# A change to a kernel

A Trainium2 kernel in raw Bass. Each change is traced through the code before it is run; then its result is given, and at the end why.

## The inputs

From the reference program:

~~~python
D_MODEL = 1024
BATCH = 1
SEQ = 256
DEPTH = 2
DEC_BATCH = 1
DEC_SEQ = 64
PAST_LEN = 512
CHUNK = 64
SUB_CHUNK = 16
N_SUB = CHUNK // SUB_CHUNK
N_EVEN = (DEPTH + 1) // 2
N_ODD = DEPTH // 2
RWKV_HEADS = 8
RWKV_HEAD_DIM = 64
RWKV_DIM = RWKV_HEADS * RWKV_HEAD_DIM
DECAY_LORA = 64
AAA_LORA = 64
GATE_LORA = 128
RWKV_PROJ = 3 * RWKV_DIM + DECAY_LORA + AAA_LORA + GATE_LORA
RWKV_SPLITS = (RWKV_DIM, 2 * RWKV_DIM, 3 * RWKV_DIM, 3 * RWKV_DIM + DECAY_LORA, 3 * RWKV_DIM + DECAY_LORA + AAA_LORA)
RWKV_GN_EPS = RWKV_HEAD_DIM * 1e-5
DECAY_SCALE = 0.6065306597126334
GLA_HEADS = 4
GLA_DK = 64
GLA_DV = 128
GLA_KDIM = GLA_HEADS * GLA_DK
GLA_VDIM = GLA_HEADS * GLA_DV
GLA_GATE_RANK = 16
GLA_TAU = 16.0
GLA_PROJ = 2 * GLA_KDIM + GLA_VDIM + GLA_GATE_RANK + GLA_VDIM
GLA_SPLITS = (GLA_KDIM, 2 * GLA_KDIM, 2 * GLA_KDIM + GLA_VDIM, 2 * GLA_KDIM + GLA_VDIM + GLA_GATE_RANK)
P_AB = RWKV_PROJ + GLA_PROJ
MIX_AB = RWKV_DIM + GLA_VDIM
HGRN_HEADS = 8
D_FF = 2816
~~~

The reference program's inputs, by name, type and shape:

~~~text
x_prompt: float32 [1, 256, 1024]
x_sample: float32 [1, 64, 1024]
state_rwkv: float32 [1, 1, 8, 64, 64]
cache_rwkv_shift: float32 [1, 1, 1792]
state_gla: float32 [1, 1, 4, 64, 128]
state_hgrn: float32 [1, 1, 8, 128, 128]
w_in_ab: float32 [1, 1024, 3344]
rwkv_mu: float32 [1, 1792]
rwkv_w0: float32 [1, 512]
rwkv_w_up: float32 [1, 64, 512]
rwkv_a0: float32 [1, 512]
rwkv_a_up: float32 [1, 64, 512]
rwkv_g_up: float32 [1, 128, 512]
rwkv_k_k: float32 [1, 512]
rwkv_k_a: float32 [1, 512]
rwkv_r_k: float32 [1, 8, 64]
rwkv_gn_w: float32 [1, 512]
rwkv_gn_b: float32 [1, 512]
gla_gate_up: float32 [1, 16, 256]
gla_gate_b: float32 [1, 256]
gla_norm_w: float32 [1, 128]
w_out_ab: float32 [1, 1024, 1024]
ln_ab_g: float32 [1, 1024]
ln_ab_b: float32 [1, 1024]
ffn_w1: float32 [1, 1024, 2816]
ffn_w3: float32 [1, 1024, 2816]
ffn_w2: float32 [1, 2816, 1024]
ln_ffn_g: float32 [1, 1024]
ln_ffn_b: float32 [1, 1024]
w_in_c: float32 [1, 1024, 4096]
hgrn_lb: float32 [2, 1024]
hgrn_norm_w: float32 [1, 128]
w_out_c: float32 [1, 1024, 1024]
ln_c_g: float32 [1, 1024]
ln_c_b: float32 [1, 1024]
moe_router: float32 [1, 1024, 8]
moe_w1: float32 [1, 8, 1024, 2816]
moe_w3: float32 [1, 8, 1024, 2816]
moe_w2: float32 [1, 8, 2816, 1024]
ln_moe_g: float32 [1, 1024]
ln_moe_b: float32 [1, 1024]
~~~

## The kernel

This version passes the check below. Parts that the changes do not touch are left out, as marked.

~~~python
import numpy as np
from contextlib import ExitStack
import concourse.bass as bass
from concourse import mybir
F32 = mybir.dt.float32
F32R = mybir.dt.float32r
I32 = mybir.dt.int32
ALU = mybir.AluOpType
ACT = mybir.ActivationFunctionType
AX = mybir.AxisListType
P = 128
D = 1024
KC = D // P
T_PROMPT, T_SAMPLE = 256, 64
T = T_PROMPT + T_SAMPLE
C = 64
NCH = T // C
N_PROMPT_CH = T_PROMPT // C
LEVELS = 6
TILES = [(0, 128), (128, 128), (256, 64)]
RH, RN = 8, 64
RDIM = RH * RN
RF = RDIM // P
# ... lines 24 to 27 left out
GH, GDK, GDV = 4, 64, 128
# ... lines 29 to 34 left out
HH, HD = 8, 128
FF = 2816
FC = FF // P
NE = 8
ALPHA = 4.0 ** 0.25
NORM_EPS = 1e-5
SC = 256
# ... lines 42 to 45 left out
BLK = 128
# ... lines 47 to 51 left out
MAX_BLOCKS = -(-T // BLK)
NX = NE * (MAX_BLOCKS - 1)
def mixed_trunk(nc, ins, outs):
    ctx = ExitStack()
    with ctx:
# ... lines 57 to 61 left out
        ident = sb("ident", [P, P])
        ones = sb("ones", [P, P])
        bdones = sb("bdones", [P, P])
        utri = sb("utri", [P, P])
# ... lines 66 to 69 left out
        slots = sb("slots", [P, BLK])
        vec = sb("vec", [P, 160])
# ... lines 72 to 74 left out
        xT = sb("xT", [P, KC, T])
        arena_words = 45760
        with nc.sbuf_tensor("arena", [P, arena_words], F32) as arena:
# ... lines 78 to 80 left out
        MIX0 = 26268
        HID_PART = FC // 2
        with ExitStack() as dense:
# ... lines 84 to 89 left out
            in_hi = dsb("in_hi", [P, KC, T])
# ... lines 91 to 109 left out
            def take(self, n):
                o = self.at
                self.at += n
                assert self.at <= self.end, (self.at, self.end)
                return arena[:, o:o + n]
# ... lines 115 to 120 left out
        XS = tok(r.take(RPC * T), RPC)
        aT = tok(r.take(RF * T), RF)
        bT = tok(r.take(RF * T), RF)
        kkT = tok(r.take(RF * T), RF)
        PRC = r.take(RF * 2 * T).rearrange("p (f a t) -> p f a t", f=RF, a=2)
        QT = tok(r.take(RF * T), RF)
        KT = tok(r.take(RF * T), RF)
        GT = tok(r.take(RF * T), RF)
# ... lines 129 to 133 left out
        oT = tok(r.take(8 * T), 8)
# ... lines 135 to 143 left out
        vrow = early.take(2 * P).rearrange("p (a n) -> p a n", a=2)
# ... lines 145 to 150 left out
        TV = m.take(2 * RDIM).rearrange("p (b n) -> p b n", b=2)
        TQ = m.take(2 * RDIM).rearrange("p (b n) -> p b n", b=2)
        TK = m.take(2 * RDIM).rearrange("p (b n) -> p b n", b=2)
# ... lines 154 to 165 left out
        def attention_buffers(reg, F, heads, width, share=False):
# ... lines 167 to 176 left out
        gla = attention_buffers(Region(mix0, dense_top), 2, GH, 2 * GDV)
        gla.update(F=2, heads=GH, q=gq, k=gk, v=gv, b=gla_b, O=oT[:, 4:8, :], sq=lw, gate=gog,
                   name="gla", vdim=GDV)
# ... lines 180 to 183 left out
        sq = tok(arena[:, NORM0 + KC * T:HID0], KC)
        h_ = Region(0, MIX0)
        hq = tok(h_.take(HH * T), HH)
        hf = tok(h_.take(HH * T), HH)
        hi = tok(h_.take(HH * T), HH)
# ... lines 189 to 194 stand in the diff
        xtok = e_.take(3 * D).rearrange("p (i n) -> p i n", i=3)
        acc = tok(e_.take(KC * T), KC)
        sq2 = tok(e_.take(KC * T), KC)
        pick = e_.take(3 * BLK).rearrange("p (i n) -> p i n", i=3)
        pickw = e_.take(3 * BLK).rearrange("p (i n) -> p i n", i=3)
# ... lines 200 to 204 left out
        compact = e_.take(NX * NX).rearrange("p (j c) -> p j c", j=NX)
# ... lines 206 to 211 left out
        mean = sb("mean", [P, T])
        lbw = sb("lbw", [P, 8, HH])
        eps_gn = sb("eps_gn", [P, 1])
        eps_norm = sb("eps_norm", [P, 1])
# ... lines 216 to 222 left out
        cnt = sb("cnt", [P, NE])
        cand = sb("cand", [P, 8, NX])
        extra_i = sb("extra_i", [P, 2, NX], I32)
        bases = sb("bases", [P, NX])
        n_extra = sb("n_extra", [P, 4], I32)
        V, vloads, at = {}, [], [0, 0]
# ... lines 229 to 244 left out
        for n in ("hgrn_lb", "hgrn_norm_w", "ln_c_g", "ln_c_b", "ln_moe_g", "ln_moe_b"):
            vector(n, rows_of(ins[n]), 1)
        def vcol(name, j=0):
            return vec[:, V[name] + j:V[name] + j + 1]
        names = {}
# ... lines 250 to 257 stand in the diff
        for stage, each in (("res", KC), ("ln_full", 2), ("centered", KC), ("sq", KC), ("std", 1), ("scaled", KC), ("ln", KC)):
# ... lines 259 to 270 stand in the diff
                names[name] = sem(name)
            return names[name]
        def at_count(name, value=1):
            return S(name), shared.get(name, (name, 0))[1] + value
# ... lines 275 to 278 left out
        AB_COLS = [i * SC for i in range(RPROJ // SC)] + [G0, G0 + GK, G0 + 2 * GK, G0 + 2 * GK + SC, GO0, GO0 + SC]
# ... lines 280 to 298 left out
        AB_T, OUT_T = 0, len(AB_COLS)
        FFN_T = OUT_T + D // SC
        W2_T = FFN_T + 2 * STRIPS
        INC_T = W2_T + 3 * (D // SC)
        OUTC_T = INC_T + 4 * D // SC
# ... lines 304 to 308 left out
        def bc(ap, axis, n):
            shape = list(ap.shape)
            return ap.unsqueeze(axis).to_broadcast(shape[:axis] + [n] + shape[axis:])
        def chunk(c):
            return slice(c * C, (c + 1) * C)
# ... lines 314 to 322 left out
        IN_C_FIRST = 11
# ... lines 324 to 337 left out
        where = {}
        @block.tensor
        def _(pe):
            turn = [0]
            owner = [None] * 8
            def take(name, taken, value):
                k = turn[0] % 8
                turn[0] += 1
                if owner[k]:
                    pe.wait_ge(*at_count(owner[k][0], owner[k][1]))
                owner[k] = (taken, value)
                where[name] = bank[k]
                return bank[k]
# ... lines 351 to 358 left out
            def dense_pair(i, stage, name, j0, full, taken):
                two = [take((name, j0 + j), taken, j0 + j + 1) for j in range(2)]
                for h in range(2):
                    w_ = weights(2 * i + h)
                    for j in range(2):
                        for k in range(4 * h, 4 * h + 4):
                            if j == 0 and j0 == 0:
                                pe.wait_ge(*at_count("in_lo", KC * stage + k + 1))
                            mm = product(two[j], w_, k - 4 * h, j, in_hi[:, k, :], in_lo[:, k, :], k == 0, k == KC - 1)
                        if h == 1:
                            mm.then_inc(S(full), 1)
# ... lines 370 to 388 stand in the diff
            for n in range(3 * RF):
                f = n % RF
                w = (wup, aup, gup)[n // RF]
                b = take(("lora", n), "lora_done", n + 1)
                pe.matmul(b[:, 0:T], w[:, f * P:(f + 1) * P], XS[:, 13 if n >= 2 * RF else 12, :],
                          start=True, stop=True).then_inc(S("lora_full"), 1)
            dense_pair(AB_T + 8, 0, "ab", 16, "ab_full", "ab_done")
            for g in range(2):
                b = take(("last", g), "last_rows", g + 1)
                pe.transpose(b[0:RPC, 0:P], last[:, g, :], ident[:, :]).then_inc(S("last_full"), 1)
            dense_pair(AB_T + 9, 0, "ab", 18, "ab_full", "ab_done")
            pe.wait_ge(*at_count("kk_squares", 1))
            for f in range(RF):
                b = take(("kk", f), "kk_norm", f + 1)
                pe.matmul(b[:, 0:T], bdones[:, :], KT[:, f, :], start=True, stop=True).then_inc(S("kk_full"), 1)
# ... lines 404 to 524 left out
            def attention(a, between=None):
                n_, F, NH = a["name"], a["F"], a["heads"]
                pars = NH // F
                W = P // pars
                banks = max(1, pars)
                for lv in range(LEVELS + 1):
                    pe.wait_ge(*at_count(n_ + "_z", lv + 1))
                    zb = (a["Z"], a["KD"])[lv % 2]
                    for c in range(NCH):
                        for par in range(pars):
# ... lines 535 to 537 left out
                            for f in range(F):
                                left, right = (a["k"], a["q"]) if lv == 0 else (zb, zb)
                                mm = pe.matmul(b[0:C, f * C:(f + 1) * C], left[rows, f, chunk(c)],
                                               right[rows, f, chunk(c)], start=(f == 0), stop=(f == F - 1),
                                               skip_group_check=True)
                            mm.then_inc(S(n_ + "_sc_full"), 1)
                    if between:
                        between(lv)
# ... lines 546 to 555 stand in the diff
                            tv += 1
                            for k in range(m_):
                                mm = pe.transpose(b[0:C, k * P:(k + 1) * P], src[:, k0 + k, chunk(c)], ident[:, :])
# ... lines 559 to 561 left out
                    b = take((n_, "o", c), n_ + "_o", c + 1)
                    for hh in range(NH):
                        f, par = hh // pars, hh % pars
                        pe.matmul(b[:, hh * C:(hh + 1) * C], a["S"][:, g, f, par * P:(par + 1) * P],
                                  a["Z"][:, f, chunk(c)], start=(hh == 0), stop=False, skip_group_check=True)
# ... lines 567 to 573 stand in the diff
                    per = 4 // pars
                    for k0 in range(0, F, per):
                        i = c * (F // min(per, F)) + k0 // per
                        b = take((n_, "ds", i), n_ + "_s", c + 1)
# ... lines 578 to 584 stand in the diff
                for hh in range(NH):
                    b = take((n_, "rms", hh), n_ + "_rms", hh + 1)
                    pe.matmul(b[:, 0:T], ones[:, :], a["sq"][:, hh, :], start=True, stop=True)\
# ... lines 588 to 607 left out
            for i in range(D // SC):
                two = [take(("w2", 2 * i + j), "ffn_res", 2 * i + j + 1) for j in range(2)]
                for gi, (r0, n) in enumerate(W2_GROUPS):
                    for h in range(2):
# ... lines 612 to 623 left out
                        elif gi < len(W2_GROUPS) - 1:
                            mm.then_inc(S("w2_part_used"), 1)
            layer_norm("ffn")
            def in_c(i):
# ... lines 628 to 635 stand in the diff
            pe.wait_ge(*at_count("c_ln", KC))
            for i, (t0, n) in enumerate(TILES):
                for k0 in (0, 4):
# ... lines 639 to 675 left out
            def expert_block(n, e, j_extra):
                later = not isinstance(n, int)
# ... lines 678 to 751 left out
        def _(dve):
            chain = [0]
            def link(ins_):
                chain[0] += 1
                ins_.then_inc(S("dve_chain"), 1)
                dve.wait_ge(S("dve_chain"), chain[0])
            def dense_rest(i):
                for m_ in (2 * i, 2 * i + 1):
                    dve.wait_ge(*at_count("dense_hi", m_ + 1))
                    src, words = half_of(m_)
                    dve.tensor_tensor(wd_lo[:, m_ % DENSE_UNITS, 0:words], src, wd_hi[:, m_ % DENSE_UNITS, 0:words],
# ... lines 763 to 774 stand in the diff
            link(dve.tensor_tensor(lbw[:, 0, :], l0, lbw[:, 6, :], ALU.subtract))
            dve.tensor_tensor(lbw[:, 1, :], l1, lbw[:, 6, :], ALU.subtract).then_inc(S("lb_in"), 1)
            dve.wait_ge(*at_count("lb_exp"))
            link(dve.tensor_tensor(lbw[:, 7, :], lbw[:, 2, :], lbw[:, 6, :], ALU.add))
            link(dve.reciprocal(lbw[:, 5, :], lbw[:, 7, :]))
# ... lines 780 to 783 left out
            dve.tensor_copy(PR[:, :, T_PROMPT + 1:T_PROMPT + 2].rearrange("p f a -> p (f a)"),
                            vec[:, V["shift"]:V["shift"] + RPC]).then_inc(S("shift_row"), 1)
            dve.wait_ge(*at_count("shift_row"))
            for f in range(RPC):
# ... lines 788 to 795 left out
                dve.scalar_tensor_tensor(XS[:, f, T_PROMPT:T], XS[:, f, T_PROMPT:T], vcol("mu", f),
                                         PR[:, f, T_PROMPT + 2:T + 2], ALU.mult, ALU.add).then_inc(S("xs"), 1)
# ... lines 798 to 809 left out
            for f in range(RF):
                ins_ = dve.tensor_scalar(kkT[:, f, :], XS[:, 4 + f, :], vcol("rwkv_k_k", f), None, ALU.mult)
            link(ins_)
            dve.tensor_tensor(KT, kkT, kkT, ALU.mult).then_inc(S("kk_squares"), 1)
# ... lines 814 to 829 stand in the diff
            dve.tensor_tensor(PRC[:, :, 0, :], s2, kkT, ALU.mult).then_inc(S("bonus_in"), 1)
            dve.tensor_tensor(PRC[:, :, 1, :], s1, XS[:, 0:4, :], ALU.mult)
            dve.tensor_copy(dC[:, :, :], s1.rearrange("p f (c t) -> p f c t", c=NCH)[:, :, :, C - 1])
            dve.tensor_tensor(QT, QT, lw, ALU.mult)
            dve.tensor_tensor(KT, KT, lw, ALU.mult).then_inc(S("rwkv_ready"), 1)
# ... lines 835 to 929 left out
            dve.tensor_tensor(oT[:, 0:RF, :], oT[:, 0:RF, :], GT, ALU.mult).then_inc(S("rwkv_out"), 1)
# ... lines 931 to 935 left out
            def attention(a, between=None):
                n_, F, NH = a["name"], a["F"], a["heads"]
                pars = NH // F
# ... lines 939 to 945 left out
                def select(lv):
                    for c in range(NCH):
                        for par in range(pars):
                            i = lv * NCH * pars + c * pars + par
                            dve.wait_ge(*at_count(n_ + "_sc_full", i + 1))
                            src = where[n_, "sc", i][0:C, 0:F * C].rearrange("p (f t) -> p f t", f=F)
                            dst = a["Sc"][0:C, c, par * F:(par + 1) * F, :]
                            if lv == 0:
                                ins_ = dve.tensor_tensor(dst, src, bc(ident[0:C, 0:C], 1, F), ALU.mult)
                            else:
                                dve.wait_ge(*at_count(n_ + "_sc", i + 1 - NCH * pars))
                                ins_ = dve.copy_predicated(dst, bc(upper[:, lv - 1, :].bitcast(I32), 1, F), src)
# ... lines 958 to 988 left out
                dve.tensor_tensor(a["KD"], a["KD"], a["k"], ALU.mult).then_inc(S(n_ + "_qk"), 1)
                dve.wait_ge(*at_count(n_ + "_qk"))
                dve.wait_ge(*at_count(n_ + "_state_in", 16 * pars))
                per = min(4 // pars, F)
                for c in range(NCH):
# ... lines 994 to 996 left out
                    for k0 in range(0, F, per):
# ... lines 998 to 1000 left out
                        for k in range(per):
                            f = k0 + k
                            for par in range(pars):
                                rows = slice(W * par, W * par + W)
                                st = a["S"][rows, g, f, par * P:(par + 1) * P]
                                up = dve.scalar_tensor_tensor(st, st, ends[rows, f, c:c + 1],
# ... lines 1007 to 1017 stand in the diff
                for k in range(KC):
                    dve.scalar_tensor_tensor(r_[:, k, :], where[n_, "sum"][:, 0:T], -1.0 / D, r_[:, k, :], ALU.mult, ALU.add)\
# ... lines 1020 to 1026 stand in the diff
            def residual(full, taken, name, next_tiles):
                for j in range(KC):
                    for i in next_tiles[j]:
                        dense_rest(i)
                    dve.wait_ge(*at_count(full, j + 1))
                    dve.scalar_tensor_tensor(res[:, j, :], xT[:, j, :], ALPHA, where[name, j][:, 0:T],
                                             ALU.mult, ALU.add).then_inc(S(taken), 1)
                dve.wait_ge(*at_count(taken, KC))
            log_sigmoid(gla, gla["b"], gla["KD"])
            dve.tensor_scalar(gla["Z"], gla["KD"], 1.0 / GLA_TAU, None, ALU.mult).then_inc(S("gla_z"), 1)
# ... lines 1037 to 1064 left out
            for k in range(HH):
                ins_ = dve.tensor_scalar(hgrn["Z"][:, k, :], hgrn["KD"][:, k, :], lbw[:, 4, k:k + 1], None, ALU.add)
            ins_.then_inc(S("hgrn_gap"), 1)
            dve.wait_ge(*at_count("hgrn_gap"))
            link(dve.tensor_scalar(hgrn["KD"], hgrn["Z"], 0.0, None, ALU.max))
# ... lines 1070 to 1073 left out
            for k in range(HH):
                dve.tensor_scalar(hgrn["Z"][:, k, :], hgrn["Z"][:, k, :], lbw[:, 3, k:k + 1], 0.0, ALU.add, ALU.min)
                ins_ = dve.tensor_scalar(hf[:, k, :], hf[:, k, :], lbw[:, 5, k:k + 1], None, ALU.mult)
            ins_.then_inc(S("hgrn_z"), 1)
# ... lines 1078 to 1080 left out
            attention(hgrn, lambda lv: dense_rest(INC_T + IN_C_FIRST + lv) if IN_C_FIRST + lv <= 4 * KC // 2 else None)
            input_rest(4, hq)
            residual("out_c_full", "c_res", "out_c", ahead(OUTC_T + 1, 1, KC - 2))
            layer_norm("c", "ln_c_g")
# ... lines 1085 to 1092 stand in the diff
            dve.wait_ge(*at_count("logits_done", 3))
            sel, pr_, wp = rt[:, 0], rt[:, 1], rt[:, 2]
            t3 = rt[:, 3, :, 0:1].rearrange("p i a -> p (i a)")
# ... lines 1096 to 1119 left out
            dve.tensor_scalar(rt[:, 6], sel, -1.0, 1e6, ALU.add, ALU.mult).then_inc(S("chosen"), 1)
            dve.wait_ge(*at_count("chosen"))
            for i in range(3):
                dve.wait_ge(*at_count("pos_full", i + 1))
                dve.tensor_tensor(pos[:, :, i:i + 1].rearrange("p e a -> p (e a)"), where["pos", i][:, 0:NE],
                                  rt[:, 6, i, :], ALU.add).then_inc(S("pos_done"), 1)
# ... lines 1126 to 1144 stand in the diff
                   .then_inc(S("e_lo"), 1)
            def add_rows(n, k, b):
                dve.wait_ge(S("e_scatter"), KC * (n - 1) + k + 1)
                dve.tensor_tensor(acc[:, k, :], acc[:, k, :], b[:, 0:T], ALU.add).then_inc(S("e_added"), 1)
            def expert_block(n, e, j_extra):
                later = not isinstance(n, int)
# ... lines 1151 to 1160 left out
                for i in range(3):
                    ins_ = dve.tensor_scalar(pick[:, i, :], slots[:, :], cur[:, i:i + 1], None, ALU.is_equal)
                ins_.then_inc(S("e_map"), 1)
                dve.wait_ge(S("e_map"), n + 1)
                for i in range(3):
                    ins_ = dve.tensor_scalar(pickw[:, i, :], pick[:, i, :], wcur[:, i:i + 1], None, ALU.mult)
# ... lines 1167 to 1179 left out
                for half in range(2):
                    dve.wait_ge(S("e_rows_hi"), n * 2 + half + 1)
                    dve.tensor_tensor(xe_lo[:, 4 * half:4 * half + 4, :], E_SCR[half][:, :].rearrange("p (k n) -> p k n", k=4),
                                      xe_hi[:, 4 * half:4 * half + 4, :], ALU.subtract).then_inc(S("e_rows"), 1)
# ... lines 1184 to 1189 left out
                for s in range(1, STRIPS):
# ... lines 1191 to 1193 left out
                    weight_rest(n, 6 * s + 4)
                    weight_rest(n, 6 * s + 5)
                    hidden(s)
# ... lines 1197 to 1202 stand in the diff
            def last_rows(n):
                for k in range(KC):
                    add_rows(n, k, bank[k % 4])
# ... lines 1206 to 1209 left out
        def _(act):
            chain = [0]
            def link(ins_):
                chain[0] += 1
                ins_.then_inc(S("act_chain"), 1)
                act.wait_ge(S("act_chain"), chain[0])
            def dense_rounded(i):
                act.wait_ge(*at_count(f"tile_in{i % DENSE_RING}", 16 * (i // DENSE_RING + 1)))
                for m_ in (2 * i, 2 * i + 1):
                    before = m_ - DENSE_UNITS
                    if before >= 0 and before % 2 == 0:
                        act.wait_ge(*at_count("dense_half", before // 2 + 1))
                    elif before >= 0:
# ... lines 1223 to 1243 stand in the diff
            act.wait_ge(*at_count("lb_sum", 1))
            act.activation(lbw[:, 7, :], lbw[:, 7, :], ACT.Ln).then_inc(S("lb_ln"), 1)
# ... lines 1246 to 1248 left out
            def projected(i):
                for j in (2 * i, 2 * i + 1):
                    act.wait_ge(*at_count("ab_full", j + 1))
                    b = where["ab", j]
                    if dests[j] is None:
                        act.activation(PR[:, j, 1:T_PROMPT + 1], b[:, 0:T_PROMPT], ACT.Copy)
                        act.activation(PR[:, j, T_PROMPT + 2:T + 2], b[:, T_PROMPT:T], ACT.Copy).then_inc(S("ab_done"), 1)
# ... lines 1256 to 1266 left out
            for n in range(3 * RF):
                act.wait_ge(*at_count("lora_full", n + 1))
                f, b = n % RF, where["lora", n][:, 0:T]
                if n < RF:
                    ins_ = act.activation(lw[:, f, :], b, ACT.Sigmoid, bias=vcol("rwkv_w0", f))
                elif n < 2 * RF:
                    ins_ = act.activation(aT[:, f, :], b, ACT.Sigmoid, bias=vcol("rwkv_a0", f))
                else:
                    ins_ = act.activation(GT[:, f, :], b, ACT.Copy)
                ins_.then_inc(S("lora_done"), 1)
            dense_rounded(AB_T + 9)
            act.wait_ge(*at_count("decay_sums"))
            act.activation(s2, s1, ACT.Exp).then_inc(S("decay_exp"), 1)
            act.wait_ge(*at_count("decay_exp", 1))
            act.activation(s1, bT, ACT.Exp).then_inc(S("decay_exp"), 1)
# ... lines 1282 to 1290 stand in the diff
            projected(9)
            dense_rounded(AB_T + 11)
            projected(10)
            dense_rounded(AB_T + 12)
# ... lines 1295 to 1297 left out
            act.activation(gz_s[:, :], where["ab", len(dests)][0:GR, 0:T], ACT.Copy).then_inc(S("ab_done"), 1)
# ... lines 1299 to 1302 left out
            for batch in BATCHES:
                for bi, c in enumerate(batch):
                    for n, dst in enumerate((TV, TQ, TK)):
                        act.wait_ge(*at_count("tm_full", 3 * c + n + 1))
                        act.activation(dst[0:C, bi, :], where["tm", 3 * c + n][0:C, :], ACT.Copy).then_inc(S("tm_done"), 1)
# ... lines 1308 to 1320 left out
            for c in range(NCH):
                act.wait_ge(*at_count("ot_full", c + 1))
                act.activation(oT[:, 0:RF, chunk(c)], where["ot", c][:, 0:RF * C].rearrange("p (f t) -> p f t", f=RF),
                               ACT.Copy).then_inc(S("ot_done"), 1)
            def softplus_neg_abs(a, x):
                link(act.activation(a["E"], x, ACT.Abs))
                link(act.activation(a["E"], a["E"], ACT.Exp, scale=-1.0))
                act.activation(a["E"], a["E"], ACT.Ln, bias=1.0).then_inc(S(a["name"] + "_softplus"), 1)
            def attention(a, between=None):
                n_, F, NH = a["name"], a["F"], a["heads"]
                pars = NH // F
                for lv in range(1, LEVELS + 1):
                    L = 1 << lv
                    hl = L // 2
                    eb = a["E"].rearrange("p f t -> p (f t)").rearrange("p (n l) -> p n l", l=L)
                    act.wait_ge(*at_count(n_ + "_dist", lv))
                    act.activation(eb[:, :, hl:L], eb[:, :, hl:L], ACT.Exp)
                    act.activation(eb[:, :, 0:hl], eb[:, :, 0:hl], ACT.Exp, scale=-1.0).then_inc(S(n_ + "_e"), 1)
                    if between:
                        between(lv)
# ... lines 1341 to 1349 stand in the diff
                            act.wait_ge(*at_count(n_ + "_tm_full", tv))
                            act.activation(dst[0:C, k0 * P:(k0 + m_) * P], where[n_, "tm", tv - 1][0:C, 0:m_ * P], ACT.Copy)\
                               .then_inc(S(n_ + "_tm"), 1)
                    act.wait_ge(*at_count(n_ + "_o_full", c + 1))
                    act.activation(a["O"][:, :, chunk(c)],
                                   where[n_, "o", c][:, 0:NH * C].rearrange("p (h t) -> p h t", h=NH), ACT.Copy)\
                       .then_inc(S(n_ + "_o"), 1)
                act.wait_ge(*at_count(n_ + "_o", NCH))
                act.wait_ge(*at_count(n_ + "_ds_full", NCH * F * pars // 4))
# ... lines 1359 to 1373 stand in the diff
                    act.activation(xT[:, k, :], r_, ACT.Identity, bias=vcol(f"ln_{n_}_b", k)).then_inc(S(n_ + "_ln"), 1)
                    if stage is not None:
                        act.activation(in_hi[:, k, :], r_, ACT.Identity, bias=vcol(f"ln_{n_}_b", k)).then_inc(S("in_hi"), 1)
            softplus_neg_abs(gla, gla["b"])
# ... lines 1378 to 1386 stand in the diff
            for j in range(FC):
                dense_rounded(FFN_T + j + 1)
                if j % 2 == 0:
                    for jj in (j, j + 1):
# ... lines 1391 to 1393 left out
                        act.activation(ff_s[:, jj % 4, :], where["h1", jj][:, 0:T], ACT.Silu).then_inc(S("h1_done"), 1)
# ... lines 1395 to 1397 left out
            def in_c(i):
                for j in (2 * i, 2 * i + 1):
                    act.wait_ge(*at_count("in_c_full", j + 1))
                    dst = (hq, hf, hi, hg)[j // KC][:, j % KC, :]
                    act.activation(dst, where["in_c", j][:, 0:T], ACT.Silu if j // KC in (0, 3) else ACT.Copy)\
                       .then_inc(S("in_c_done"), 1)
# ... lines 1404 to 1406 left out
            act.wait_ge(*at_count("in_c_done", 16))
# ... lines 1408 to 1411 left out
            act.activation(hf, hf, ACT.Sigmoid, scale=-1.0).then_inc(S("hgrn_sig"), 1)
# ... lines 1413 to 1415 left out
            in_c(9)
            dense_rounded(INC_T + 11)
            def rest_of_in_c(lv):
                if IN_C_FIRST + lv - 2 < 4 * KC // 2:
# ... lines 1420 to 1428 stand in the diff
            act.wait_ge(*at_count("xtok_zero"))
            for j in range(6):
# ... lines 1431 to 1435 left out
            act.activation(rt[:, 1], lg[:, :, :], ACT.Exp).then_inc(S("router_exp"), 1)
            def weight_rounded(n, i):
# ... lines 1438 to 1440 left out
                act.activation(w_hi[:, i % UNITS, :], moe_ring[:, MOE_RING - 1 - i % MOE_RING, :], ACT.Copy).then_inc(S("e_hi"), 1)
# ... lines 1442 to 1445 left out
            def expert_block(n, e, j_extra):
                later = not isinstance(n, int)
# ... lines 1448 to 1481 left out
                act.activation(pickT[:, :], E_SCR[1][:, 0:T], ACT.Copy).then_inc(S("e_pickt"), 1)
# ... lines 1483 to 1490 left out
        def _(pool):
            chain = [0]
            def link(ins_):
                chain[0] += 1
                ins_.then_inc(S("pool_chain"), 1)
                pool.wait_ge(S("pool_chain"), chain[0])
# ... lines 1497 to 1505 stand in the diff
                rows = slice(64 * par, 64 * par + 64)
                link(pool.memset(bdones[rows, rows], 1.0))
            link(pool.memset(mask_pr[:, :, :], 1.0))
            keep(mask_pr[:, 0, :], [[1, C]], -1, -1)
# ... lines 1510 to 1529 left out
            link(pool.iota(cand[:, 2, :].rearrange("p (r e) -> p r e", e=NE), [[0, MAX_BLOCKS - 1], [1, NE]], base=0,
                           channel_multiplier=0, allow_small_or_imprecise_dtypes=True))
            link(pool.iota(cand[:, 3, :].rearrange("p (r e) -> p r e", e=NE), [[BLK, MAX_BLOCKS - 1], [0, NE]], base=BLK,
                           channel_multiplier=0, allow_small_or_imprecise_dtypes=True))
# ... lines 1534 to 1539 left out
        def _(sp):
# ... lines 1541 to 1544 left out
            def load_tile(i):
                src, n, _, _ = tiles[i]
# ... lines 1547 to 1622 left out
            for i in range(3):
                sp.wait_ge(*at_count("y_done", 2 * i + 2))
                dst = outs[0][0][i * P:(i + 1) * P, :] if i < 2 else outs[1][0]
# ... lines 1626 to 1629 left out
def kernel(**inputs):
# ... lines 1631 to 1640 left out
    for i, shape in enumerate(_OUTS):
        outs.append(nc.dram_tensor(f"out_{i}", shape, _mybir.dt.float32, kind="ExternalOutput").ap())
# ... lines 1643 to 1645 left out
~~~

## The check

Each version is built for the chip and then run in the instruction-level simulator with its race detector on. The run must end, and the outputs must be finite and agree with the reference within bounds. A version can fail by a data race, a semaphore race, a deadlock, NaN or inf, wrong values, a read of memory that it has not written, or a refusal by the build. The simulator fills memory that was never written with NaN and refuses most reads of bytes that still belong to an earlier tile.

## Change 1, to the kernel above

~~~diff
--- before.py
+++ after.py
@@ -189,6 +189,8 @@
         hg = tok(h_.take(HH * T), HH)
         hb = tok(h_.take(HH * T), HH)
         hgrn = attention_buffers(h_, HH, HH, HD, share=True)
+        hgrn["TVs"] = arena[:, MIX0:MIX0 + NCH * D].rearrange("p (c n) -> p c n", c=NCH)
+        gla["TVs"] = None
         hgrn.update(F=HH, heads=HH, q=hq, k=hf, v=hi, b=hb, O=hq, sq=hgrn["E"], gate=hg,
                     name="hgrn", vdim=HD)
         e_ = Region(0, split_at)
@@ -250,8 +252,8 @@
         shared = {}
         for stage, of_gla in (("z", LEVELS + 1), ("sc", (LEVELS + 1) * NCH * 2), ("sc_full", (LEVELS + 1) * NCH * 2),
                               ("qk", 1), ("tm", 2 * NCH), ("tm_full", 2 * NCH), ("s", NCH), ("o", NCH), ("o_full", NCH),
-                              ("ds_full", NCH), ("osq", 1), ("rms", GH), ("rms_full", GH), ("min", 1), ("softplus", 1),
-                              ("dist", LEVELS + 1), ("e", LEVELS + 2), ("s_zero", 2), ("b", 2), ("out", 1),
+                              ("ds_full", NCH), ("osq", 1), ("rms", GH), ("rms_full", GH), ("min", 1), ("softplus", 1), ("gated", 1),
+                              ("dist", LEVELS + 1), ("e", LEVELS + 2), ("s_zero", 2), ("b", 2), ("out", GH),
                               ("state_in", 32), ("stored", 64)):
             shared["gla_" + stage] = ("attention_" + stage, 0)
             shared["hgrn_" + stage] = ("attention_" + stage, of_gla)
@@ -259,12 +261,12 @@
             for i, n_ in enumerate(("ab", "ffn", "c", "moe")):
                 shared[n_ + "_" + stage] = ("norm_" + stage, i * each)
         count = 0
-        for stage, n in (("vec_full", 2), ("x_full", KC), ("lora_full", 3 * RF), ("last_full", 2), ("kk_full", RF),
+        for stage, n in (("x_full", KC), ("vec_full", 2), ("lora_full", 3 * RF), ("last_full", 2), ("kk_full", RF),
                          ("bonus_full", RF), ("h0_full", 1), ("gate_full", 2)):
             shared[stage] = ("prepared", count)
             count += n
         shared["lora_done"], shared["gate_done"] = ("low_rank_done", 0), ("low_rank_done", 3 * RF)
-        shared["vec_done"], shared["x_done"] = ("first_copies", 0), ("first_copies", 2)
+        shared["x_done"], shared["vec_done"] = ("first_copies", 0), ("first_copies", KC)
         def S(name):
             name = shared.get(name, (name, 0))[0]
             if name not in names:
@@ -370,19 +372,20 @@
                     if h == 0:
                         mm.then_inc(S("dense_half"), 1)
             pe.wait_ge(*at_count("masks", 1))
-            pe.wait_ge(*at_count("vectors_in", 16 * len(vloads)))
-            for t in range(2):
-                n = at[t]
-                b = take(("vec", t), "vec_done", t + 1)
-                pe.transpose(b[:, 0:n], vrow[0:n, t, :], ident[0:n, 0:n]).then_inc(S("vec_full"), 1)
             pe.wait_ge(*at_count("x_in", 48))
             for k in range(KC):
                 b = take(("x", k), "x_done", k + 1)
                 for i, (t0, n) in enumerate(TILES):
                     mm = pe.transpose(b[:, t0:t0 + n], xst[0:n, i, k * P:(k + 1) * P], ident[0:n, 0:n])
                 mm.then_inc(S("x_full"), 1)
+            pe.wait_ge(*at_count("vectors_in", 16 * len(vloads)))
+            for t in range(2):
+                n = at[t]
+                b = take(("vec", t), "vec_done", t + 1)
+                pe.transpose(b[:, 0:n], vrow[0:n, t, :], ident[0:n, 0:n]).then_inc(S("vec_full"), 1)
             for i in range(RPC // 2 + 1):
                 dense_pair(AB_T + i, 0, "ab", 2 * i, "ab_full", "ab_done")
+            pe.wait_ge(*at_count("masks", 2))
             pe.wait_ge(*at_count("last_copied", 2))
             pe.wait_ge(*at_count("lora_in", 2))
             pe.wait_ge(*at_count("small_in", 16 * 6))
@@ -546,10 +549,11 @@
                 pe.wait_ge(*at_count(n_ + "_qk", 1))
                 pe.wait_ge(*at_count(n_ + "_sc", (LEVELS + 1) * NCH * pars))
                 pe.wait_ge(*at_count(n_ + "_state_in", 16 * pars))
-                tv = 0
+                tv = 2 * NCH if a["TVs"] is not None else 0
                 for c in range(NCH):
                     g = 0 if c < N_PROMPT_CH else 1
-                    for src, dst_n, per in ((a["v"], NH, 4), (a["KD"], F, 4)):
+                    TV_ = a["TV"] if a["TVs"] is None else a["TVs"][:, c, :]
+                    for src, dst_n, per in (((a["v"], NH, 4),) if a["TVs"] is None else ()) + ((a["KD"], F, 4),):
                         for k0 in range(0, dst_n, per):
                             m_ = min(per, dst_n - k0)
                             b = take((n_, "tm", tv), n_ + "_tm", tv + 1)
@@ -567,7 +571,7 @@
                     pe.wait_ge(*at_count(n_ + "_tm", tv))
                     for hh in range(NH):
                         f, par = hh // pars, hh % pars
-                        mm = pe.matmul(b[:, hh * C:(hh + 1) * C], a["TV"][0:C, hh * P:(hh + 1) * P],
+                        mm = pe.matmul(b[:, hh * C:(hh + 1) * C], TV_[0:C, hh * P:(hh + 1) * P],
                                        a["Sc"][0:C, c, par * F + f, :], start=False, stop=(hh == NH - 1),
                                        skip_group_check=True)
                     mm.then_inc(S(n_ + "_o_full"), 1)
@@ -578,7 +582,7 @@
                         for k in range(min(per, F)):
                             f = k0 + k
                             mm = pe.matmul(b[:, k * P * pars:(k + 1) * P * pars], a["TK"][0:C, f * P:(f + 1) * P],
-                                           a["TV"][0:C, f * P * pars:(f + 1) * P * pars],
+                                           TV_[0:C, f * P * pars:(f + 1) * P * pars],
                                            start=(k == 0), stop=(k == min(per, F) - 1), skip_group_check=True)
                         mm.then_inc(S(n_ + "_ds_full"), 1)
                 pe.wait_ge(*at_count(n_ + "_osq", 1))
@@ -628,8 +632,23 @@
                 dense_pair(INC_T + i, 3, "in_c", 2 * i, "in_c_full", "in_c_done")
             for i in range(IN_C_FIRST):
                 in_c(i)
-            attention(hgrn, lambda lv: in_c(IN_C_FIRST + lv) if IN_C_FIRST + lv < OUTC_T - INC_T
-                      else pe.wait_ge(*at_count("in_c_done", 4 * KC)))
+            def v_rows(chunks):
+                for c in chunks:
+                    for half in range(2):
+                        b = take(("hgrn", "tm", 2 * c + half), "hgrn_tm", 2 * c + half + 1)
+                        for k in range(4):
+                            mm = pe.transpose(b[0:C, k * P:(k + 1) * P], hi[:, 4 * half + k, chunk(c)], ident[:, :])
+                        mm.then_inc(S("hgrn_tm_full"), 1)
+            def between_levels(lv):
+                if IN_C_FIRST + lv < OUTC_T - INC_T:
+                    in_c(IN_C_FIRST + lv)
+                elif lv < LEVELS:
+                    pe.wait_ge(*at_count("in_c_done", 3 * KC))
+                    v_rows((0, 1))
+                else:
+                    v_rows(range(2, NCH))
+                    pe.wait_ge(*at_count("in_c_done", 4 * KC))
+            attention(hgrn, between_levels)
             for i in range(D // SC):
                 dense_pair(OUTC_T + i, 4, "out_c", 2 * i, "out_c_full", "c_res")
             layer_norm("c")
@@ -763,12 +782,14 @@
                                       ALU.subtract).then_inc(S("dense_lo"), 1)
             def input_rest(stage, x):
                 for k in range(KC):
+                    if stage == 0:
+                        dve.wait_ge(*at_count("x_done", k + 1))
                     dve.wait_ge(*at_count("in_hi", KC * stage + k + 1))
                     dve.tensor_tensor(in_lo[:, k, :], x[:, k, :], in_hi[:, k, :], ALU.subtract).then_inc(S("in_lo"), 1)
+            dense_rest(AB_T)
             input_rest(0, xT)
-            dense_rest(AB_T)
             dve.wait_ge(*at_count("vec_done", 2))
-            dve.wait_ge(*at_count("masks"))
+            dve.wait_ge(*at_count("masks", 2))
             dve.wait_ge(*at_count("pr_zero"))
             l0, l1 = vec[:, V["hgrn_lb"]:V["hgrn_lb"] + HH], vec[:, V["hgrn_lb"] + HH:V["hgrn_lb"] + 2 * HH]
             link(dve.tensor_tensor(lbw[:, 6, :], l0, l1, ALU.max))
@@ -814,16 +835,17 @@
             dense_rest(AB_T + 9)
             dense_rest(AB_T + 10)
             dve.wait_ge(*at_count("lora_done", 2 * RF))
-            dve.wait_ge(*at_count("kk_norm", RF))
+            for f in range(RF):
+                dve.wait_ge(*at_count("kk_full", f + 1))
+                dve.tensor_scalar(QT[:, f, :], where["kk", f][:, 0:T], 1e-24, None, ALU.max).then_inc(S("kk_norm"), 1)
             for f in range(RF):
                 dve.tensor_scalar(KT[:, f, :], aT[:, f, :], -1.0, vcol("rwkv_k_a", f), ALU.add, ALU.mult)
-            link(dve.tensor_scalar(QT, QT, 1e-12, None, ALU.max))
             link(dve.scalar_tensor_tensor(KT, KT, 1.0, XS[:, 4:8, :], ALU.add, ALU.mult))
-            link(dve.reciprocal(QT, QT))
-            link(dve.tensor_tensor(kkT, kkT, QT, ALU.mult))
             for f in range(RF):
                 dve.scalar_tensor_tensor(oT[:, f, :], XS[:, f, :], vcol("rwkv_r_k", f), KT[:, f, :],
                                          ALU.mult, ALU.mult).then_inc(S("bonus_row"), 1)
+            dve.wait_ge(*at_count("decay_exp", 4))
+            link(dve.tensor_tensor(kkT, kkT, QT, ALU.mult))
             link(dve.tensor_tensor(QT, aT, kkT, ALU.mult))
             dve.wait_ge(*at_count("bonus_row", RF))
             dve.wait_ge(*at_count("decay_exp", 3))
@@ -1007,11 +1029,15 @@
                                                               ps[rows, (k * pars + par) * P:(k * pars + par + 1) * P],
                                                               ALU.mult, ALU.add)
                     up.then_inc(S(n_ + "_s"), 1)
-                dve.wait_ge(*at_count(n_ + "_rms", NH))
-                link(dve.reciprocal(a["sq"], a["sq"]))
-                link(dve.tensor_tensor(a["O"], a["O"], a["sq"], ALU.mult))
-                dve.scalar_tensor_tensor(a["O"], a["O"], vcol("gla_norm_w" if n_ == "gla" else "hgrn_norm_w"), a["gate"],
-                                         ALU.mult, ALU.mult).then_inc(S(n_ + "_out"), 1)
+                dve.wait_ge(*at_count(n_ + "_o", NCH))
+                dve.scalar_tensor_tensor(a["gate"], a["O"], vcol("gla_norm_w" if n_ == "gla" else "hgrn_norm_w"), a["gate"],
+                                         ALU.mult, ALU.mult).then_inc(S(n_ + "_gated"), 1)
+                dve.wait_ge(*at_count(n_ + "_gated"))
+                dve.wait_ge(*at_count(n_ + "_osq"))
+                for hh in range(NH):
+                    dve.wait_ge(*at_count(n_ + "_rms", hh + 1))
+                    dve.tensor_tensor(a["O"][:, hh, :], a["gate"][:, hh, :], a["sq"][:, hh, :], ALU.mult)\
+                       .then_inc(S(n_ + "_out"), 1)
             def layer_norm(n_, g_):
                 r_, q_ = res_of(n_), sq_of(n_)
                 dve.wait_ge(*at_count(n_ + "_ln_full", 1))
@@ -1020,7 +1046,6 @@
                        .then_inc(S(n_ + "_centered"), 1)
                 dve.wait_ge(*at_count(n_ + "_std"))
                 dve.wait_ge(*at_count(n_ + "_centered", KC))
-                link(dve.reciprocal(mean[:, :], mean[:, :]))
                 for k in range(KC):
                     dve.scalar_tensor_tensor(r_[:, k, :], r_[:, k, :], vcol(g_, k), mean[:, :], ALU.mult, ALU.mult)\
                        .then_inc(S(n_ + "_scaled"), 1)
@@ -1085,8 +1110,6 @@
             dve.wait_ge(*at_count("c_ln", KC))
             link(dve.memset(lg[:, :, :], 0.0))
             dve.memset(xtok[:, 2, :], 0.0).then_inc(S("xtok_zero"), 1)
-            for k in range(KC):
-                dve.tensor_scalar(acc[:, k, :], xT[:, k, :], ALPHA, None, ALU.mult)
             for i, (t0, n) in enumerate(TILES):
                 dve.wait_ge(*at_count("logit_full", i + 1))
                 dve.tensor_copy(lg[0:n, i, :], where["logit", i][0:n, 0:NE]).then_inc(S("logits_done"), 1)
@@ -1126,19 +1149,22 @@
             dve.wait_ge(*at_count("pos_full", 4))
             dve.tensor_copy(cnt[:, :], where["count", 0][:, 0:NE]).then_inc(S("pos_done"), 1)
             dve.wait_ge(*at_count("pos_done", 4))
-            for r_ in range(1, MAX_BLOCKS):
-                ins_ = dve.tensor_scalar(cand[:, 0, (r_ - 1) * NE:r_ * NE], cnt[:, :], BLK * r_ + 0.5, None, ALU.is_gt)
-            link(ins_)
-            link(dve.tensor_tensor_scan(cand[:, 1, :], ones[:, 0:NX], cand[:, 0, :], 0.0, ALU.mult, ALU.add))
-            link(dve.tensor_tensor(cand[:, 1, :], cand[:, 1, :], cand[:, 0, :], ALU.mult))
-            link(dve.tensor_scalar(cand[:, 1, :], cand[:, 1, :], -1.0, None, ALU.add))
-            for src, dst in ((2, extra_i[:, 0, :]), (3, bases[:, :])):
-                link(dve.tensor_tensor(compact[:, :, :], bc(cand[:, 1, :], 1, NX), bc(slots[:, 0:NX], 2, NX), ALU.is_equal))
-                link(dve.tensor_tensor(compact[:, :, :], compact[:, :, :], bc(cand[:, src, :], 1, NX), ALU.mult))
-                link(dve.tensor_reduce(cand[:, 4, :], compact[:, :, :], AX.X, ALU.add))
-                link(dve.tensor_copy(dst, cand[:, 4, :]))
-            link(dve.tensor_reduce(cand[:, 5, 0:1], cand[:, 0, :], AX.X, ALU.add))
-            dve.tensor_copy(n_extra[:, 0:1], cand[:, 5, 0:1]).then_inc(S("extras_known"), 1)
+            def residual_and_extras():
+                for k in range(KC):
+                    dve.tensor_scalar(acc[:, k, :], xT[:, k, :], ALPHA, None, ALU.mult).then_inc(S("acc_ready"), 1)
+                for r_ in range(1, MAX_BLOCKS):
+                    ins_ = dve.tensor_scalar(cand[:, 0, (r_ - 1) * NE:r_ * NE], cnt[:, :], BLK * r_ + 0.5, None, ALU.is_gt)
+                link(ins_)
+                link(dve.tensor_tensor_scan(cand[:, 1, :], ones[:, 0:NX], cand[:, 0, :], 0.0, ALU.mult, ALU.add))
+                link(dve.tensor_tensor(cand[:, 1, :], cand[:, 1, :], cand[:, 0, :], ALU.mult))
+                link(dve.tensor_scalar(cand[:, 1, :], cand[:, 1, :], -1.0, None, ALU.add))
+                for src, dst in ((2, extra_i[:, 0, :]), (3, bases[:, :])):
+                    link(dve.tensor_tensor(compact[:, :, :], bc(cand[:, 1, :], 1, NX), bc(slots[:, 0:NX], 2, NX), ALU.is_equal))
+                    link(dve.tensor_tensor(compact[:, :, :], compact[:, :, :], bc(cand[:, src, :], 1, NX), ALU.mult))
+                    link(dve.tensor_reduce(cand[:, 4, :], compact[:, :, :], AX.X, ALU.add))
+                    link(dve.tensor_copy(dst, cand[:, 4, :]))
+                link(dve.tensor_reduce(cand[:, 5, 0:1], cand[:, 0, :], AX.X, ALU.add))
+                dve.tensor_copy(n_extra[:, 0:1], cand[:, 5, 0:1]).then_inc(S("extras_known"), 1)
             def weight_rest(n, i):
                 dve.wait_ge(S("e_hi"), HALVES * n + i + 1)
                 dve.tensor_tensor(w_lo[:, i % UNITS, :], moe_ring[:, MOE_RING - 1 - i % MOE_RING, :], w_hi[:, i % UNITS, :], ALU.subtract)\
@@ -1197,6 +1223,8 @@
                     if s < STRIPS - 1:
                         weight_rest(n, 6 * s + 6)
                         weight_rest(n, 6 * s + 7)
+                    if not later and s == 1:
+                        residual_and_extras()
                     if later and s <= KC:
                         add_rows(n, s - 1, E_SCR[1])
                 hidden_rest(STRIPS - 1)
@@ -1223,21 +1251,21 @@
                         act.wait_ge(*at_count(tiles[before // 2][2], tiles[before // 2][3]))
                     src, words = half_of(m_)
                     act.activation(wd_hi[:, m_ % DENSE_UNITS, 0:words], src, ACT.Copy).then_inc(S("dense_hi"), 1)
-            def input_rounded(x):
+            def input_rounded(x, ready):
                 for k in range(KC):
+                    act.wait_ge(*ready(k))
                     act.activation(in_hi[:, k, :], x[:, k, :], ACT.Copy).then_inc(S("in_hi"), 1)
             for table, row, rows, ap in vloads:
                 act.dma_start(vrow[row:row + rows, table, :], ap).then_inc(S("vectors_in"), 16)
+            dense_rounded(AB_T)
+            for k in range(KC):
+                act.wait_ge(*at_count("x_full", k + 1))
+                act.activation(in_hi[:, k, :], where["x", k][:, 0:T], ACT.Copy).then_inc(S("in_hi"), 1)
+                act.activation(xT[:, k, :], where["x", k][:, 0:T], ACT.Copy).then_inc(S("x_done"), 1)
             for t in range(2):
                 act.wait_ge(*at_count("vec_full", t + 1))
                 o = 0 if t == 0 else 91
                 act.activation(vec[:, o:o + at[t]], where["vec", t][:, 0:at[t]], ACT.Copy).then_inc(S("vec_done"), 1)
-            for k in range(KC):
-                act.wait_ge(*at_count("x_full", k + 1))
-                act.activation(xT[:, k, :], where["x", k][:, 0:T], ACT.Copy).then_inc(S("x_done"), 1)
-            dense_rounded(AB_T)
-            act.wait_ge(*at_count("x_done", KC))
-            input_rounded(xT)
             act.wait_ge(*at_count("lb_in"))
             link(act.activation(lbw[:, 2, :], lbw[:, 0, :], ACT.Exp))
             act.activation(lbw[:, 6, :], lbw[:, 1, :], ACT.Exp).then_inc(S("lb_exp"), 1)
@@ -1282,9 +1310,9 @@
             act.activation(lw, bT, ACT.Exp, scale=-1.0).then_inc(S("decay_exp"), 1)
             projected(8)
             dense_rounded(AB_T + 10)
-            for f in range(RF):
-                act.wait_ge(*at_count("kk_full", f + 1))
-                act.activation(QT[:, f, :], where["kk", f][:, 0:T], ACT.Sqrt).then_inc(S("kk_norm"), 1)
+            act.wait_ge(*at_count("kk_norm", RF))
+            link(act.activation(QT, QT, ACT.Ln))
+            act.activation(QT, QT, ACT.Exp, scale=-0.5).then_inc(S("decay_exp"), 1)
             for g in range(2):
                 act.wait_ge(*at_count("last_full", g + 1))
                 act.activation(lrow[:, g, :], where["last", g][0:RPC, 0:P], ACT.Copy).then_inc(S("last_rows"), 1)
@@ -1341,9 +1369,9 @@
                 act.wait_ge(*at_count(n_ + "_dist", LEVELS + 1))
                 act.activation(a["E"], a["b"], ACT.Exp).then_inc(S(n_ + "_e"), 1)
                 act.activation(a["KD"], a["KD"], ACT.Exp, scale=-1.0).then_inc(S(n_ + "_e"), 1)
-                tv = 0
+                tv = 2 * NCH if a["TVs"] is not None else 0
                 for c in range(NCH):
-                    for dst, cnt_ in ((a["TV"], NH), (a["TK"], F)):
+                    for dst, cnt_ in (((a["TV"], NH),) if a["TVs"] is None else ()) + ((a["TK"], F),):
                         for k0 in range(0, cnt_, 4):
                             m_ = min(4, cnt_ - k0)
                             tv += 1
@@ -1359,15 +1387,16 @@
                 act.activation(a["sq"], a["O"], ACT.Square).then_inc(S(n_ + "_osq"), 1)
                 for hh in range(NH):
                     act.wait_ge(*at_count(n_ + "_rms_full", hh + 1))
-                    act.activation(a["sq"][:, hh, :], where[n_, "rms", hh][:, 0:T], ACT.Sqrt,
-                                   bias=eps_norm[:, :], scale=1.0 / a["vdim"]).then_inc(S(n_ + "_rms"), 1)
+                    link(act.activation(a["sq"][:, hh, :], where[n_, "rms", hh][:, 0:T], ACT.Ln,
+                                        bias=eps_norm[:, :], scale=1.0 / a["vdim"]))
+                    act.activation(a["sq"][:, hh, :], a["sq"][:, hh, :], ACT.Exp, scale=-0.5).then_inc(S(n_ + "_rms"), 1)
             def layer_norm(n_, stage=None):
                 for k in range(KC):
                     act.wait_ge(*at_count(n_ + "_centered", k + 1))
                     act.activation(sq_of(n_)[:, k, :], res_of(n_)[:, k, :], ACT.Square).then_inc(S(n_ + "_sq"), 1)
                 act.wait_ge(*at_count(n_ + "_ln_full", 2))
-                act.activation(mean[:, :], where[n_, "sqs"][:, 0:T], ACT.Sqrt, bias=eps_norm[:, :], scale=1.0 / D)\
-                   .then_inc(S(n_ + "_std"), 1)
+                link(act.activation(mean[:, :], where[n_, "sqs"][:, 0:T], ACT.Ln, bias=eps_norm[:, :], scale=1.0 / D))
+                act.activation(mean[:, :], mean[:, :], ACT.Exp, scale=-0.5).then_inc(S(n_ + "_std"), 1)
                 for k in range(KC):
                     act.wait_ge(*at_count(n_ + "_scaled", k + 1))
                     r_ = res_of(n_)[:, k, :]
@@ -1378,9 +1407,8 @@
             attention(gla)
             act.wait_ge(*at_count("rwkv_out"))
             dense_rounded(OUT_T)
-            act.wait_ge(*at_count("gla_out"))
             act.wait_ge(*at_count("gla_stored", 64))
-            input_rounded(oT)
+            input_rounded(oT, lambda k: at_count("rwkv_out") if k < RF else at_count("gla_out", k - RF + 1))
             for i in range(OUT_T + 1, FFN_T + 1):
                 dense_rounded(i)
             layer_norm("ab", 2)
@@ -1420,9 +1448,13 @@
                     in_c(IN_C_FIRST + lv - 2)
                 if IN_C_FIRST + lv <= 4 * KC // 2:
                     dense_rounded(INC_T + IN_C_FIRST + lv)
+                if lv == LEVELS:
+                    for i in range(2 * NCH):
+                        act.wait_ge(*at_count("hgrn_tm_full", i + 1))
+                        act.activation(hgrn["TVs"][0:C, i // 2, (i % 2) * 512:(i % 2 + 1) * 512],
+                                       where["hgrn", "tm", i][0:C, :], ACT.Copy).then_inc(S("hgrn_tm"), 1)
             attention(hgrn, rest_of_in_c)
-            act.wait_ge(*at_count("hgrn_out"))
-            input_rounded(hq)
+            input_rounded(hq, lambda k: at_count("hgrn_out", k + 1))
             for i in range(OUTC_T + 1, ND):
                 dense_rounded(i)
             layer_norm("c")
@@ -1497,9 +1529,11 @@
             def keep(m, pattern, base, mult, op=ALU.is_ge):
                 link(pool.affine_select(out=m, in_=m, compare_op=op, fill=0.0, base=base, pattern=pattern,
                                         channel_multiplier=mult))
-            for m_ in (ident, ones, utri):
+            link(pool.memset(ident[:, :], 1.0))
+            pool.affine_select(out=ident[:, :], in_=ident[:, :], compare_op=ALU.is_equal, fill=0.0, base=0,
+                               pattern=[[-1, P]], channel_multiplier=1).then_inc(S("masks"), 1)
+            for m_ in (ones, utri):
                 link(pool.memset(m_[:, :], 1.0))
-            keep(ident[:, :], [[-1, P]], 0, 1, ALU.is_equal)
             keep(utri[:, :], [[1, P]], -1, -1)
             link(pool.memset(bdones[:, :], 0.0))
             for par in range(2):
~~~

### Trace

1. Hunks in the diff's order.
- h189: adds `hgrn["TVs"]`, words MIX0 to MIX0+5120 of `arena`; `gla["TVs"]` is None.
- h250: new stage "gated" (offset 1); "out" offset becomes GH.
- h259: `x_full`/`vec_full` and `x_done`/`vec_done` swap places in "prepared" and "first_copies".
- h370 (PE): x transposes come before the vector ones; adds `masks` 2.
- h546, h567, h578 (PE): hgrn reads v rows from TVs, with `tv` starting at 10.
- h628 (PE): `v_rows` and `between_levels`.
- h763 (DVE): `dense_rest` before `input_rest`, a per-k `x_done` wait, `masks` 2.
- h814 (DVE): kk norm is clamped from PSUM, one QT clamp and one reciprocal are removed, a wait for `decay_exp` 4 is added.
- h1007, h1020 (DVE): gate product first, per-head output; reciprocals removed.
- h1085, h1126, h1197 (DVE): acc scaling and extras move into the first expert block.
- h1223, h1282, h1341, h1359, h1378, h1420 (ACT): in_hi comes straight from PSUM, Ln/Exp replaces Sqrt, TVs copies are added, waits become per k.
- h1497 (Pool): ident is built first and increments `masks`.

2. Do the swapped shared counters match the issue order? PE issues 8 x_full, then 2 vec_full, then 12 lora, 2 last and 4 kk. The offsets are x 0, vec 8, lora 10, last 22, kk 24. ACT increments x_done 8 times, then vec_done twice, with offsets 0 and 8. Vec banks are turns 8 and 9, which wait for x_done 1 and 2. The numbers agree.

3. Could the start deadlock? ACT runs `dense_rounded(AB_T)`, which waits for a tile DMA, then the x copies. DVE runs `dense_rest(AB_T)`, then `input_rest` with x_done k+1 and in_hi k+1. PE needs in_lo only at its first pair. There is no cycle. in_hi is a `dsb` tensor. Where xst lies is left out.

4. Masks: `ident` increments first, and its memset is linked before `affine_select`. PE uses only ident before its wait for 2, and DVE waits for 2. The final increment is in left-out lines, and the old waits for 1 imply that it exists.

5. kk on PE: turns 44 to 47 take banks last owned by turns 36 to 39, namely lora 10 and 11 and ab 16 and 17. ACT releases these through lora_done and `projected(8)`, before it waits for `kk_norm` RF. DVE waits for `kk_full` 1 to 4 and increments kk_norm 1 to 4. ACT then runs a linked Ln and an Exp, and decay_exp goes from 3 to 4. DVE's wait for 4 precedes `kkT*QT`. No cycle appears, and QT has its producers fenced.

6. Which waits left with the removed DVE block? Before, the order was:
   four `dve.tensor_scalar(KT[:, f, :], aT[:, f, :], -1.0, ...)`, then `link(dve.tensor_scalar(QT, QT, 1e-12, ...))`, then `link(dve.scalar_tensor_tensor(KT, KT, 1.0, XS[:, 4:8, :], ...))`.
   The link on the QT clamp increments dve_chain and makes DVE wait for it. That wait stood between the KT writes and the read of KT.

7. The new order by hand. f=0: wait kk_full 1, write QT[0], kk_norm 1. f=3: wait kk_full 4, write QT[3], kk_norm 4. Then KT[0], KT[1], KT[2] and KT[3] are written, none with an increment. The next instruction is `link(dve.scalar_tensor_tensor(KT, KT, 1.0, ...))`. Its wait comes after itself, so it does not order its own input. It reads all 4*320 elements per partition of KT and also writes them in place.

8. Does anything else order those writes? The last wait before them is kk_full 4, a PE event that precedes them. KT has no semaphore until `rwkv_ready`. Could the queue order suffice? The Trainium skill's VectorE page states that the DRAIN does not make a same-engine read after write safe, and asks for a semaphore. The kernel itself fences such pairs everywhere printed, for example `link(ins_)` between the four kkT writes and the product that reads kkT. So KT[3] (and KT[0..2]) is written and then read with nothing ordering the two. This is a data race on every run, regardless of timing elsewhere.

9. The other KT hazard: PE reads KT in the kk matmuls, and DVE overwrites it only after kk_full 4. That one is closed.

10. hgrn tm counts: gla makes 10 increments, so hgrn's offset is 10. `v_rows` adds 10, and the KD transposes run with tv 10 to 19, two per chunk. ACT mirrors them with `tv = 2 * NCH`. At lv 5, PE takes 4 banks, and the fifth sc bank of lv 6 waits for tm 1. ACT copies i=0 after its level 6 exponentials, for which the level 6 z is not held up. It then waits for tm_full 5 onward, which PE reaches after sc 6. There is no cycle. PE waits for in_c_done 24 before reading hi, which covers j 16 to 23. Earlier users of MIX0 onward are left out.

11. Tail of attention: DVE waits for `_o` NCH, forms gate, increments gated and waits for it. It waits for osq before overwriting O, which ACT's Square reads, then for rms hh+1 per head. "out" gives 4 for gla, so the hgrn offset GH fits. ACT's Ln is linked to its Exp. In `layer_norm` the mean is produced by ACT, and `_std` plus centered KC cover DVE's reads; the removed link there guarded only the reciprocal.

12. The acc scaling increments `acc_ready` and stands before later adds; the waits around its consumers are left out. The body of `residual_and_extras` keeps its links.

13. Weighing: the only fault shown by printed lines is the lost fence between the four KT writes and the in-place `scalar_tensor_tensor` on KT. It lies early in the kernel, and the race detector should meet it before any output is compared. Values in the simulator may still be correct. The forecast is a data race on KT in the Vector stream.

Verdict before the run: it fails with a data race (chance of passing: 7 in 100).

### Result

The version failed with a data race.

~~~text
RaceCondition: Single-core race (core 0)
READ(arena) without proper synchronization with prior op WRITE(arena) which is DVE instruction #113, but this READ is only synchronized with DVE instructions through #106.
Prior Instruction I-9347 : DVE TensorScalarPtr out=[dt.float32@arena_set+16668:[[45760, 128], [1, 320]]] in=[dt.float32@arena_set+8988:[[45760, 128], [1, 320]], -1, dt.float32@vec_set+40:[[160, 128], [1, 1]]] op0=AluOpType.add reverse0=False op1=AluOpType.mult reverse1=False apply_transpose=False is_tensor_scalar_addr=False is_scalar_tensor_tensor=False is_tensor_tensor_scan=False negate_second_output=False 
Current Instruction I-9351 : DVE TensorScalarPtr out=[dt.float32@arena_set+16668:[[45760, 128], [1, 1280]]] in=[dt.float32@arena_set+16668:[[45760, 128], [1, 1280]], 1, dt.float32@arena_set+5788:[[45760, 128], [1, 1280]]] op0=AluOpType.add reverse0=False op1=AluOpType.mult reverse1=False apply_transpose=False is_tensor_scalar_addr=False is_scalar_tensor_tensor=True is_tensor_tensor_scan=False negate_second_output=False  update:S[dve_chain]++1
~~~

## Trying a fix

Steps 6 to 8 found this. Prior DVE #113, I-9347, is the `KT` write for f=0 (320 words at 16668). I-9351 is the in-place read of all 1280. Its sync reaches only #106. A link after the fourth write restores the fence.

~~~diff
--- before.py
+++ after.py
@@ -840,5 +840,6 @@
                 dve.tensor_scalar(QT[:, f, :], where["kk", f][:, 0:T], 1e-24, None, ALU.max).then_inc(S("kk_norm"), 1)
             for f in range(RF):
-                dve.tensor_scalar(KT[:, f, :], aT[:, f, :], -1.0, vcol("rwkv_k_a", f), ALU.add, ALU.mult)
+                ins_ = dve.tensor_scalar(KT[:, f, :], aT[:, f, :], -1.0, vcol("rwkv_k_a", f), ALU.add, ALU.mult)
+            link(ins_)
             link(dve.scalar_tensor_tensor(KT, KT, 1.0, XS[:, 4:8, :], ALU.add, ALU.mult))
             for f in range(RF):
~~~

The link waits for the fourth `KT` write, and so for the three before it in the queue, before the in-place read. `dve_chain` counts itself in `chain[0]`, so no later count shifts, and the wait needs no other engine. The risk is a later fault that the early stop hid: the `TVs` words, whose earlier users are left out, or the moved `acc` and extras work. Neither shows a fault in printed lines, so a pass is likely. Chance of passing: 80 in 100.

The patched version passed the check.

The run confirms that the linked fourth write cures the race in the simulator, and the check found no second fault; the patched version was not run on a chip. It adds no surplus order and undoes nothing. "no later count shifts" is false: each later `dve_chain` increment and wait is one higher, and they stay matched.

## Why change 1 failed

The rule that decides the case comes from the message: a DVE read needs a wait or an explicit drain that covers the earlier DVE write of the same bytes. Queue order is not counted as one. Before the change, the `link` of the QT clamp protected these lines, since its wait also covered the earlier `KT` writes.

Harm on a chip is unclear and was not run. The Trainium skill's VectorE page measured stale data in a just-written tail, and says that one intervening DVE op removed it. Here three ops separate the f = 0 write from the reader, and the f = 3 slice, written immediately before, is read only after 960 other elements.

The trace in hindsight. Steps 6 to 8 decided it: they found the unfenced `KT` pair, and the run stopped on it.

Step 8 is false where it says "KT has no semaphore until `rwkv_ready`": the earlier write of the squares into `KT` increments `kk_squares`, and the in-place `scalar_tensor_tensor` on `KT` increments `dve_chain` through `link`. The `bonus_row` products that read `KT` also come before `rwkv_ready`. The missing increment is only on the four writes from `aT`.

Step 12 is false where it says that the waits around the consumers of `acc` are left out: the consumer `add_rows` is printed with its wait for `e_scatter`. The links in `residual_and_extras` come after the `acc` scaling, so their waits also cover it before `add_rows` reads `acc`.

Steps 3, 4, 10 and 12 rested partly on left-out lines (the place of xst, the last `masks` increment, earlier users of MIX0, the other consumers of acc). The patched version keeps all those changes, and the check found no fault there.

To carry over. When a change deletes a linked DVE instruction, list the DVE writes before it that its wait also covered, and check that each is still covered by a wait before the next DVE read of the same bytes.
